# A change to a kernel

A Trainium2 kernel in raw Bass. Each change is traced through the code before it is run; then its result is given, and at the end why.

## The inputs

From the reference program:

~~~python
D_MODEL = 1024
BATCH = 1
SEQ = 256
DEPTH = 2
HEAD_DIM = 64
N_MIX_HEADS = D_MODEL // HEAD_DIM
CONV_WIDTH = D_MODEL // 4
CONV_GROUPS = CONV_WIDTH // HEAD_DIM
RET_HEADS = (N_MIX_HEADS - CONV_GROUPS) // 2
MOBA_HEADS = N_MIX_HEADS - CONV_GROUPS - RET_HEADS
RET_WIDTH = RET_HEADS * HEAD_DIM
MOBA_WIDTH = MOBA_HEADS * HEAD_DIM
IN_COLS = 4 * RET_WIDTH + 3 * MOBA_WIDTH + 3 * CONV_WIDTH
CONV_K = 3
RET_CHUNK = 128
MOBA_BLOCK = 256
MOBA_TOPK = 3
MOBA_Q_CHUNK = 16
REL_BUCKETS = 32
REL_MAX_DIST = 128
ROPE_BASE = 10000.0
D_FF = 256 * ((8 * D_MODEL // 3 + 255) // 256)
DN_ALPHA = (2.0 * DEPTH) ** 0.25
DN_BETA = (8.0 * DEPTH) ** -0.25
LN_EPS = 1e-5
F32 = jnp.float32
CTX_LEN = 256
GRID_W = 64
N_Q_HEADS = 8
N_KV_HEADS = 2
GQA_GROUP = N_Q_HEADS // N_KV_HEADS
Q_WIDTH = N_Q_HEADS * HEAD_DIM
KV_WIDTH = N_KV_HEADS * HEAD_DIM
CONV_WIDTH_2 = D_MODEL - Q_WIDTH
CONV_KERNEL = 31
IN_COLS_2 = Q_WIDTH + 2 * KV_WIDTH + 2 * CONV_WIDTH_2
Q_BLOCK = 128
def setup_inputs(seed=0):
    out = dict(first_inputs(seed))
    for name, value in second_inputs(seed + 1).items():
        if name != "x":
            out[name + "_2"] = value
    return out
def setup_inputs(seed=0):
    import zlib
    import numpy as np
    out = dict(_drawn_inputs(seed))
    spreads = {}
    factors = {'rel_bias': 3.522,
     'q_gain_2': 8.0,
     'k_gain_2': 8.0,
     'conv_b_2': 3.861,
     'ln_g_2': 4.602,
     'ln_b_2': 5.14,
     'beta_attn_2': 5.265,
     'beta_conv_2': 5.383,
     'final_g_2': 2.825}
    for name, (base, spread) in spreads.items():
        noise = np.random.default_rng([zlib.crc32(name.encode()), seed]).standard_normal(out[name].shape)
        drawn = base * np.exp(spread * noise) if base else spread * noise
        out[name] = __import__('jax').numpy.asarray(drawn.astype(out[name].dtype))
    for name, factor in factors.items():
        out[name] = (out[name] * factor).astype(out[name].dtype)
    return out
~~~

## The kernel

This version passes the check below. Parts that the changes do not touch are left out, as marked.

~~~python
from collections import namedtuple
from contextlib import ExitStack
import concourse.bass as bass
import numpy as np
from concourse import mybir
F32 = mybir.dt.float32
I32 = mybir.dt.int32
U32 = mybir.dt.uint32
ALU = mybir.AluOpType
ACT = mybir.ActivationFunctionType
AX = mybir.AxisListType.X
P = 128
D = 1024
S = 256
TT = S // P
DK = D // P
L = 2
HD = 64
RET_H, MOBA_H = 6, 6
# ... lines 20 to 29 left out
CW2, TAPS2 = 512, 31
# ... lines 31 to 34 left out
EH, EK, TOPK = 8, 128, 16
PICKS = EH * TOPK
# ... lines 37 to 39 left out
RING = 8
BESIDE = RING + TT
# ... lines 42 to 56 left out
ROW_AT, TURNS_TAKEN, LAST_USE = ring_plan(256)
NSCALE = 4
TAP_HEADS = 12
# ... lines 60 to 65 stand in the diff
WS = 4
WCOL = 4096
MODS_N, MODP, MODW = 6, 4, D // 4
# ... lines 69 to 77 left out
PER_LAYER = ("inputs_loaded rows_loaded late_rows_loaded stored groups_done dve_step silu_ready gates_loaded stat_ready "
             "root_ready norm_ready xT_ready cols_ready proj_ready conv_in_ready rot_ready qkT_ready max_ready probs_ready "
             "probsT_ready ret_ready conv_ready conv_read pad_ready diag_ready act_in_ready act_out_ready merged_ready "
             "catT_ready mix_read y_scale_ready y_read h_ready picksT_ready keysT_ready score_read up_read conv_done "
             "gelu_done hidden_ready picks_ready rows_used gelu_ready coef_ready weights_spread scaled_rows_used scale_ready "
             "h_copied sums_added down_read").split()
# ... lines 84 to 91 left out
    def of(self, *name):
        return self.at[name]
class Banks:
    def __init__(self, pe, banks):
        self.pe, self.banks, self.i, self.read_out = pe, banks, 0, {}
    def take(self, sem, value):
        b = self.banks[self.i % len(self.banks)]
        self.i += 1
        self.hold(b, sem, value)
# ... lines 101 to 105 left out
        self.banks, self.i = [x for x in self.in_turn() if x != b], 0
    def put_back(self, b):
        self.banks, self.i = [b] + self.in_turn(), 0
    def hold(self, b, sem, value):
        if b in self.read_out:
            self.pe.wait_ge(*self.read_out[b])
        self.read_out[b] = (sem, value)
# ... lines 113 to 126 left out
def program(nc, A, out):
    with ExitStack() as ctx:
        named = {}
        def sem(name):
            return ctx.enter_context(nc.semaphore(name))
# ... lines 132 to 135 left out
        mod_stored = [sem(f"mod_stored{i}") for i in range(2)]
        row_landed = [sem(f"row_landed{i}") for i in range(BESIDE)]
        pair_landed = [sem(f"pair_landed{i}") for i in range(PLACES)]
        first_loaded = [sem(f"first_loaded{i}") for i in range(WS)]
# ... lines 140 to 146 stand in the diff
        mod_loaded = [sem(f"mod_loaded{i}") for i in range(3)]
        mod_bias_loaded = sem("mod_bias_loaded")
        keys_loaded = sem("keys_loaded")
        up_loaded = [sem(f"up_loaded{i}") for i in range(UPS)]
        down_loaded = [sem(f"down_loaded{i}") for i in range(2)]
        left_used = sem("left_used")
        beside_used = sem("beside_used")
        ctx_loaded = sem("ctx_loaded")
        tables_loaded = sem("tables_loaded")
        final_loaded = sem("final_loaded")
        final_ready = sem("final_ready")
        out_stored = sem("out_stored")
        def layer_signals(which):
            return Signals(weights_loaded=[sem(f"weights_loaded{i}_{which}") for i in range(WS)],
                           **{name: sem(f"{name}_{which}") for name in PER_LAYER})
        layers = [layer_signals(l) for l in range(L)]
        first_and_last = [(one.weights_loaded[0].num, one[-1].num) for one in layers]
        def clear_layer(pool, l):
            pool.sem_clear(range(first_and_last[l][0], first_and_last[l][1] + 1))
            pool.sem_inc(cleared, 1)
        mod_dram = nc.dram_tensor("mod_dram", (L, 2, 6 * D), F32, kind="Internal").ap()
        rel_dram = nc.dram_tensor("rel_dram", (MOBA_H, 2 * S - 1), F32, kind="Internal")
        bias_dram = nc.dram_tensor("bias_dram", (P, MOBA_H * 3 * P), F32, kind="Internal").ap()
# ... lines 170 to 178 left out
        X = sbuf("X", [P, TT, D])
        W = sbuf("W", [P, WS, WCOL])
        XT = sbuf("XT", [P, DK, S])
        CT = sbuf("CT", [P, DK, S])
        ROWS = sbuf("ROWS", [P, RING, D])
        H = sbuf("H", [P, TT, D])
# ... lines 185 to 187 left out
        WGT = sbuf("WGT", [P, TT, PICKS])
        DOT = sbuf("DOT", [P, TT, PICKS])
# ... lines 190 to 196 stand in the diff
        COEF = sbuf("COEF", [P, TT, PICKS])
        BASE = sbuf("BASE", [P, 1])
# ... lines 199 to 203 left out
        PS = ctx.enter_context(nc.psum_tensor("PS", [P, 8, 512], F32))
        x_dram = A["x"].rearrange("o (t p) d -> p (o t) d", p=P)
# ... lines 206 to 209 left out
        def wview(name, l, o, n):
            return A[name][:, D * o:D * (o + n)].rearrange("l (p k n) -> l p k n", p=P, k=DK)[l]
# ... lines 212 to 220 left out
        def transposes(pe, s, banks, groups, name, src, n_k, sem_, base, width=P):
# ... lines 222 to 241 left out
        def first_load(sp, c, layer):
            if layer < L:
                name, n = "w_in", 512
                sp.dma_start(wslot(c, DK, n), wview(name, layer, c * 512, n)).then_inc(first_loaded[c], 16)
            else:
                name, o, n = CHUNKS2[c]
                sp.dma_start(wslot(c, DK, n), wview(name, layer - L, o, n)).then_inc(first_loaded[c], 16)
# ... lines 249 to 253 left out
        def small_rows(sp, l):
# ... lines 255 to 259 left out
            for i, name in enumerate(("ln_g_2", "ln_b_2")):
                sp.dma_start(LNR[:, i, :], A[name].rearrange("(o l) n -> l o n", o=1)[l].to_broadcast([P, CW2])).then_inc(gains_loaded, 16)
        def raw_load(sp, l):
            sp.dma_start(RAW[0:3 * FT, :], A["ffn_conv_w"].rearrange("l k (f p) -> l (k f) p", p=P)[l]).then_inc(raw_loaded, 16)
            sp.dma_start(RAW[3 * FT:3 * FT + 6, :], A["conv_w"].rearrange("l k (f p) -> l (k f) p", p=P)[l]).then_inc(raw_loaded, 16)
# ... lines 265 to 286 left out
        def left_in(engine, i):
            slot = left_slot(i)
            beside = (L * 2 * PICKS - LEFT - 1 - slot) // BESIDE + 1
            engine.wait_ge(row_landed[slot], 16 * (beside + (1 if i < RING else 2 + (i - RING) // (RING - 2))))
# ... lines 291 to 325 left out
        def mod_pe(pe, s, banks, groups, g):
# ... lines 327 to 338 left out
            ins.then_inc(s.groups_done, groups.mark("mod", g))
            groups.at["mod", g, "bank"] = b
        def mod_act(act, s, groups, g):
            act.wait_ge(s.groups_done, groups.of("mod", g))
            if g >= 2:
                act.wait_ge(mod_stored[g % 2], 32 * (g // 2))
            nc.scalar.copy(mod_rows_of(g), PS[:, groups.at["mod", g, "bank"], 0:MODW]).then_inc(mod_read, 1)
            act.wait_ge(mod_read, g + 1)
# ... lines 347 to 358 left out
        def stream_buffers(ph, latent):
# ... lines 360 to 379 left out
            AR = ROWS[:].rearrange("p k d -> p (k d)")
# ... lines 381 to 428 left out
        def stream_pe_in(pe, s, banks, groups, B, beside=None, first=0, turned=0):
            for i, (c, t) in enumerate(PROJ2_ORDER):
# ... lines 431 to 438 left out
                matmul_rows(pe, b, (0, n), lambda k: XT[:, k, t * P:(t + 1) * P],
                            lambda k: wslot(c, DK, n)[:, k, :], DK).then_inc(s.groups_done, groups.mark("proj", c, t))
                groups.at["proj", c, t, "bank"] = b
            for j in range(8):
# ... lines 443 to 446 left out
                matmul_rows(pe, b, (0, S), lambda k: wslot(c, DK, 512)[:, k, (j % 4) * P:(j % 4 + 1) * P],
                            lambda k: XT[:, k, :], DK).then_inc(s.groups_done, groups.mark("u", j))
# ... lines 449 to 454 left out
        def context_mixer_pe(pe, s, banks, groups, B, beside):
# ... lines 456 to 507 left out
            for t in range(TT):
                for c in range(2):
# ... lines 510 to 512 left out
                    matmul_rows(pe, b, (0, 512), lambda k: CT[:, 4 + k, t * P:(t + 1) * P],
                                lambda k: wslot(c, DK, 512)[:, 4 + k, :], 4).then_inc(s.groups_done, groups.mark("y", c, t))
# ... lines 515 to 526 left out
            for t in range(TT):
                for c in range(2):
                    b = banks.take(s.mix_read, t * 2 + c + 1)
                    matmul_rows(pe, b, (0, 512), lambda k: CT[:, k, t * P:(t + 1) * P],
                                lambda k: wslot(c, DK, 512)[:, k, :], 4).then_inc(s.groups_done, groups.mark("mix", c, t))
# ... lines 532 to 540 left out
        def peer_pe(pe, s, banks, groups, B, heads, first=0):
# ... lines 542 to 581 left out
        def latent_mixer_pe(pe, s, banks, groups, B, first):
# ... lines 583 to 631 left out
            def product(name, t, c, sem, value):
# ... lines 633 to 636 left out
                b = banks.take(sem, value)
                matmul_rows(pe, b, (0, 512), lambda k: CT[:, k0 + k, t * P:(t + 1) * P],
                            lambda k: wslot(c, DK, 512)[:, k0 + k, :], 4).then_inc(s.groups_done, groups.mark("product", name, t, c))
# ... lines 640 to 708 left out
        def stream_sp(sp, s, groups, B, l, who, beside=None, first=0, left=False, before=None):
# ... lines 710 to 864 left out
        def latent_mixer_act(act, s, groups, B, left):
# ... lines 866 to 875 left out
            def probs_turned(j):
# ... lines 877 to 879 left out
                nc.scalar.copy(B["PT"][:, j % 2, 0:nk], PS[:, b, 0:nk]).then_inc(s.probsT_ready, 1)
# ... lines 881 to 911 left out
            if left:
                act.wait_ge(s.stored, 16)
            for c in range(2):
                b = bank("product", "O", 0, c)
                nc.scalar.activation(H[:, 0, c * 512:(c + 1) * 512], PS[:, b, :], ACT.Copy, scale=ri[:, 0, 0:1]).then_inc(s.y_read, 1)
# ... lines 917 to 928 left out
            for c in range(2):
                b = bank("product", "Y", 1, c)
                nc.scalar.copy(H[:, 1, c * 512:(c + 1) * 512], PS[:, b, :]).then_inc(s.y_read, 1)
# ... lines 932 to 936 left out
            def second_h():
                act.wait_ge(s.score_read, 2 * heads_up_to(HEADS2, TT - 1, EH))
# ... lines 939 to 950 left out
        def copy_h(s, t):
            nc.scalar.copy(h_of(t), H[:, t, :]).then_inc(s.h_copied, 1)
        def softmax_act(act, s, B, t, h0, h1, searched):
            act.wait_ge(s.act_in_ready, searched)
            e = B["EI"][:, 2 + t, h0 * TOPK:h1 * TOPK]
            nc.scalar.activation(e, e, ACT.Exp).then_inc(s.act_out_ready, 1)
# ... lines 957 to 959 left out
        def stream_pool(pool, s, groups, B, left=False):
            if left:
                for i in range(LEFT):
                    if i >= RING:
                        pool.wait_ge(left_used, i - RING + 3)
# ... lines 965 to 1088 left out
        def context_mixer_dve(dve, s, link, norms, groups, B, SRC):
# ... lines 1090 to 1092 left out
            def conv_norm(step):
# ... lines 1094 to 1104 left out
                else:
                    dve.wait_ge(s.conv_read, TT)
                    link(nc.vector.tensor_tensor(B["Y"], B["Y"], LNR[:, 0:1, :].to_broadcast([P, TT, CW2]), ALU.mult))
                    nc.vector.tensor_tensor(B["Y"], B["Y"], LNR[:, 1:2, :].to_broadcast([P, TT, CW2]), ALU.add).then_inc(s.act_in_ready, 1)
# ... lines 1109 to 1134 left out
            for t in range(TT):
                dve.wait_ge(s.y_read, 2 * t + 2)
                for c in range(2):
                    dve.wait_ge(s.groups_done, groups.of("mix", c, t))
                    cols = slice(c * 512, (c + 1) * 512)
                    nc.vector.scalar_tensor_tensor(H[:, t, cols], PS[:, groups.at["mix", c, t, "bank"], :], o_scale[:, t:t + 1],
                                                   H[:, t, cols], ALU.mult, ALU.add).then_inc(s.mix_read, 1)
                dve.wait_ge(s.mix_read, 2 * t + 2)
                link(nc.vector.tensor_tensor(H[:, t, :], H[:, t, :], B["ROW"][0], ALU.mult))
                nc.vector.tensor_tensor(SRC[:, t, :], SRC[:, t, :], H[:, t, :], ALU.add).then_inc(s.merged_ready, 1)
# ... lines 1145 to 1147 left out
                nc.vector.tensor_tensor(H[:, t, :], H[:, t, :], B["ROW"][1], ALU.add).then_inc(s.h_ready, 1)
        def latent_mixer_dve(dve, s, link, norms, groups, B, SRC):
# ... lines 1150 to 1176 left out
            def add_product(name, t, c, scale):
# ... lines 1178 to 1180 left out
                nc.vector.scalar_tensor_tensor(H[:, t, cols], PS[:, groups.at["product", name, t, c, "bank"], :], scale,
                                               H[:, t, cols], ALU.mult, ALU.add).then_inc(s.mix_read, 1)
            def onto_x(t):
                nc.vector.tensor_tensor(SRC[:, t, :], SRC[:, t, :], H[:, t, :], ALU.add).then_inc(s.merged_ready, 1)
# ... lines 1185 to 1188 left out
            def shifted_h(t):
                nc.vector.tensor_tensor(H[:, t, :], H[:, t, :], B["ROW"][1], ALU.add).then_inc(s.h_ready, 1)
# ... lines 1191 to 1239 left out
        def search_for(dve, s, link, B, heads, latent, silus):
# ... lines 1241 to 1253 left out
            def search_keys(t, h0, h1):
                dve.wait_ge(s.score_read, 2 * heads_up_to(heads, t, h1))
# ... lines 1256 to 1355 left out
        with ExitStack() as ph:
            BC = stream_buffers(ph, False)
            CX = sbuf("CX", [P, TT, D], at=ph)
            of_context = Groups()
            AR = ROWS[:].rearrange("p k d -> p (k d)")
            ACCF, HF = (x[:].rearrange("p t d -> p (t d)") for x in (ACC, H))
            CTF, CXF = CT[:].rearrange("p k s -> p (k s)"), CX[:].rearrange("p t d -> p (t d)")
            PIECES = {FRONT: [AR[:, 0:2 * D], AR[:, 2 * D:4 * D], AR[:, 4 * D:6 * D], BC["QKT"][:]],
                      SECOND: [AR[:, 6 * D:8 * D], HF, KV[:], ACCF], TAIL: [CTF, BC["QKT"][:], ACCF, CXF]}
            VF, EIF = (BC[name][:].rearrange("p t n -> p (t n)") for name in ("V", "EI"))
            SCR = BC["BV"][:].rearrange("p h k -> p (h k)")[0:16, :]
            SCS = BC["TF"][:].rearrange("p g k -> p (g k)")[0:16, 0:P]
            REL = BC["TV"][:].rearrange("p g k -> p (g k)")[0:REL_BUCKETS + 1, 0:MOBA_H]
            BUCK = EIF[0:REL_BUCKETS + 1, 0:2 * S - 1]
            RELT = VF[0:MOBA_H, 0:2 * S - 1]
            NB = 3 * P
            HANK = [AR[:, 6 * D + h * NB:6 * D + (h + 1) * NB] for h in range(5)] + [BC["PROJ2"][:, D:D + NB]]
            of_setup = Groups()
            BIAS_BEHIND = 8
            def setup_pe(pe, banks):
# ... lines 1376 to 1384 left out
                nc.tensor.matmul(PS[0:MOBA_H, b, 0:2 * S - 1], REL, BUCK, start=True, stop=True).then_inc(s.groups_done, groups.mark("rel"))
# ... lines 1386 to 1389 left out
            def bias_pe(pe, banks):
                s, groups = layers[0], of_setup
                pe.wait_ge(s.late_rows_loaded, 12 * 16)
                for h in range(MOBA_H):
# ... lines 1394 to 1399 stand in the diff
                        src = bass.AP(rel_dram, h * (2 * S - 1) + first, [[1, P], [1, n]])
                        sp.dma_start(HANK[h][:, o:o + n], src).then_inc(layers[0].late_rows_loaded, 16)
            def bias_act(act):
                s, groups = layers[0], of_setup
                for h in range(MOBA_H):
# ... lines 1405 to 1412 stand in the diff
                sp.dma_start(SCR[8:16, :], A["c_ctx_2"].rearrange("(k p) -> k p", p=P)).then_inc(s.inputs_loaded, 16)
                sp.dma_start(C[:], A["consts"]).then_inc(consts_loaded, 16)
                for g in range(MOD_SETUP):
                    mod_bias(sp, g)
                sp.dma_start(CX[:], ctx_dram).then_inc(ctx_loaded, 16)
                for g in range(MOD_SETUP):
                    mod_load(sp, g)
# ... lines 1420 to 1425 stand in the diff
            def setup_act(act):
                s, groups = layers[0], of_setup
# ... lines 1428 to 1432 left out
                nc.scalar.copy(RELT, PS[0:MOBA_H, groups.at["rel", "bank"], 0:2 * S - 1]).then_inc(s.proj_ready, 1)
                act.wait_ge(s.proj_ready, 1)
                act.dma_start(rel_dram.ap(), RELT).then_inc(s.stored, 16)
# ... lines 1436 to 1439 left out
            def setup_dve(dve):
# ... lines 1441 to 1443 left out
                link(nc.vector.memset(SC, 0.0))
# ... lines 1445 to 1449 left out
                nc.vector.tensor_copy(SC[:, :, 0:2], PS[:, groups.at["sc", "bank"], 0:16].rearrange("p (w k) -> p k w", w=2)).then_inc(s.cols_ready, 1)
            def context_pe_cols(pe, banks):
                s, groups = layers[1], of_context
# ... lines 1453 to 1459 left out
                for g in range(MOD_SETUP):
                    pe.wait_ge(mod_read, g + 1)
# ... lines 1462 to 1466 left out
            def context_dve_cols(dve):
# ... lines 1468 to 1473 left out
                nc.vector.tensor_copy(BC["COLC"][:].rearrange("p j n -> p (j n)"), PS[:, groups.at["cols", "bank"], 0:136]).then_inc(s.cols_ready, 1)
# ... lines 1475 to 1489 left out
            def context_sp(sp):
                s, groups = layers[1], of_context
                setup_sp(sp)
                def beside(late_chunk, gates):
# ... lines 1494 to 1497 left out
                    sp.wait_ge(s.groups_done, groups.of("mod", 2))
                    mod_bias(sp, 3)
                    sp.wait_ge(s.groups_done, groups.of("mod", 3))
# ... lines 1501 to 1503 left out
                    sp.wait_ge(s.groups_done, groups.of("mod", 4))
# ... lines 1505 to 1509 left out
                stream_sp(sp, s, groups, BC, 0, 1, beside, first=1)
# ... lines 1511 to 1515 left out
                sp.dma_start(cx_dram, CXF).then_inc(s.stored, 16)
                sp.wait_ge(s.h_ready, TT)
                mod_load_piece(sp, 6, 2)
                sp.wait_ge(s.stored, 16)
                mod_load_piece(sp, 6, 3)
                sp.wait_ge(s.groups_done, groups.of("mod", 5))
                mod_bias(sp, 6)
                mod_load(sp, 7)
# ... lines 1524 to 1530 stand in the diff
                sp.wait_ge(s.groups_done, groups.of("mod", 6))
                mod_bias(sp, 7)
                mod_load(sp, 9)
                sp.wait_ge(s.groups_done, groups.of("mod", 7))
                mod_bias(sp, 8)
                mod_load(sp, 10)
                sp.wait_ge(s.groups_done, groups.of("mod", 8))
                mod_bias(sp, 9)
                mod_load(sp, 11)
                sp.wait_ge(s.groups_done, groups.of("mod", 9))
                mod_bias(sp, 10)
                sp.wait_ge(s.groups_done, groups.of("mod", 10))
# ... lines 1543 to 1554 stand in the diff
                    mod_act(act, s, groups, MOD_SETUP + i)
                setup_act(act)
                stream_act_in(act, s, groups, BC, S, beside, rooted=TT)
# ... lines 1558 to 1568 stand in the diff
                setup_dve(dve)
                dve.wait_ge(consts_loaded, 16)
                dve.wait_ge(ctx_loaded, 16)
# ... lines 1572 to 1576 left out
                for t in range(TT):
                    stream_dve_norm(dve, s, norms, BC, CX, t)
                context_dve_cols(dve)
                dve.wait_ge(layers[0].stored, 16)
                stream_dve_in(dve, s, link, norms, groups, BC, CX, 0, False, 0, turned=TT)
                context_mixer_dve(dve, s, link, norms, groups, BC, CX)
                search_keys, search_pairs, softmax_tail = search_for(dve, s, link, BC, HEADS, False, 1)
                for t in range(TT):
                    for h0, h1 in HEADS[t]:
                        search_keys(t, h0, h1)
                    search_pairs(t, 0, EH)
                for t in range(TT):
                    softmax_tail(t, 0, EH, t)
            def context_pool(pool):
                s, groups = layers[1], of_context
                pool.wait_ge(consts_loaded, 16)
                stream_pool(pool, s, groups, BC)
        with ExitStack() as ph:
            PROJ = sbuf("PROJ1", [P, TT, QKV1], at=ph)
            DEC = sbuf("DEC", [P, RET_H, 3 * P], at=ph)
            BIAS = G[:].rearrange("p (h n) -> p h n", h=MOBA_H)
# ... lines 1598 to 1602 left out
            SUM = sbuf("SUM1", [P, 2, 2 * MOBA_H], at=ph)
# ... lines 1604 to 1626 left out
            def up_half(i, half):
                s, o = (2 + half, 2) if i % UPS == 0 else (UPS - 1 - i % UPS, 2 * half)
                return W[:, s, o * D:o * D + DK * 2 * P].rearrange("p (k n) -> p k n", k=DK)
            PROJ_CH = [(o, min(512, QKV1 - o)) for o in range(0, QKV1, 512)]
            CONV_CH = [(QKV1, 512), (QKV1 + 512, 256)]
# ... lines 1632 to 1637 stand in the diff
            PROJ_ORDER = [(c, t) for t in range(TT) for c in range(3)] + [(c, t) for c in range(3, NPC) for t in range(TT)]
            TURNS = {0: 0, 2: 1}
            of_first = [Groups() for _ in range(L)]
            def first_pe(pe):
                for l in range(L):
                    s, groups = layers[l], of_first[l]
                    banks = Banks(pe, [0, 1, 2, 3])
                    if l == 0:
# ... lines 1646 to 1652 stand in the diff
                    b = banks.take(s.cols_ready, 1)
                    nc.tensor.transpose(PS[:, b, 0:3 * FT + 6], RAW[:], ident[0:3 * FT + 6, 0:3 * FT + 6]).then_inc(
                        s.groups_done, groups.mark("cols"))
                    for i, (c, t) in enumerate(PROJ_ORDER):
                        n = PROJ_CH[c][1]
                        if i in TURNS:
# ... lines 1659 to 1661 left out
                            for j in range(2):
                                b = banks.take(s.xT_ready, u * 2 + j + 1)
                                for k in range(4):
                                    o = (4 * j + k) * P
                                    ins = nc.tensor.transpose(PS[:, b, k * P:(k + 1) * P], X[:, u, o:o + P], ident)
# ... lines 1667 to 1673 left out
                        matmul_rows(pe, b, (0, n), lambda k: XT[:, k, t * P:(t + 1) * P],
                                    lambda k: wslot(c % WS, DK, n)[:, k, :], DK).then_inc(
                            s.groups_done, groups.mark("proj", c, t))
                        groups.at["proj", c, t, "bank"] = b
                    for j in range(6):
# ... lines 1679 to 1683 left out
                        matmul_rows(pe, b, (0, S), lambda k: wslot(c % WS, DK, n)[:, k, (j % 4) * P:(j % 4 + 1) * P],
                                    lambda k: XT[:, k, :], DK).then_inc(s.groups_done, groups.mark("u", j))
# ... lines 1686 to 1743 left out
                    for t in range(TT):
                        for c in range(2):
# ... lines 1746 to 1748 left out
                            matmul_rows(pe, b, (0, 512), lambda k: CT[:, k, t * P:(t + 1) * P],
                                        lambda k: wslot(c, DK, 512)[:, k, :], DK).then_inc(
                                s.groups_done, groups.mark("mix", c, t))
                            groups.at["mix", c, t, "bank"] = b
                    for t in range(TT):
# ... lines 1754 to 1761 left out
                        if t == 1:
                            pe.wait_ge(beside_used, 2 * PICKS * l + EARLY + TURNED + (RET_H + MOBA_H) * PER_HEAD + LATE)
# ... lines 1764 to 1795 left out
            def first_sp(sp):
                for l in range(L):
                    s, groups = layers[l], of_first[l]
                    if l == 0:
                        sp.wait_ge(cleared, 1)
                        sp.wait_ge(layers[1].act_out_ready, 1 + TT)
                        sp.wait_ge(layers[1].weights_spread, TT)
                    else:
                        sp.wait_ge(cleared, 2)
                        sp.wait_ge(layers[0].stored, 16)
                    def load(c):
                        name, o, n = ("w_in", *IN_CH[c]) if c < 8 else ("w_out", (c - 8) * 512, 512)
# ... lines 1808 to 1813 stand in the diff
                        sp.wait_ge(s.groups_done, groups.of(*last[c - 4]))
                        load(c)
                        if c == 4 and l + 1 < L:
                            raw_load(sp, l + 1)
                    up_v = A["w_up"].rearrange("l (f h p k n) -> l f h p k n", h=2, p=P, k=DK, n=2 * P)[l]
# ... lines 1819 to 1829 left out
                    sp.wait_ge(s.groups_done, groups.of("ms", MOBA_H - 1))
# ... lines 1831 to 1833 left out
                    if l == L - 1:
                        sp.wait_ge(s.act_in_ready, MOBA_H)
# ... lines 1836 to 1856 left out
                    if l == 0:
                        sp.wait_ge(beside_used, 2 * PICKS)
                        sp.dma_start(cs_dram[l], PROD[:]).then_inc(s.stored, 16)
            def first_act(act):
# ... lines 1861 to 1863 left out
                def x_turned(l, t):
                    for j in range(2):
                        b = bank(l, "xT", t, j)
                        nc.scalar.copy(XT[:, 4 * j:4 * j + 4, t * P:(t + 1) * P], PS[:, b, :].rearrange("p (k s) -> p k s", k=4)
                                       ).then_inc(layers[l].xT_ready, 1)
# ... lines 1869 to 1881 stand in the diff
                            x_turned(l, TURNS[i])
                        o, n = PROJ_CH[c]
                        b = bank(l, "proj", c, t)
                        nc.scalar.copy(PROJ[:, t, o:o + n], PS[:, b, 0:n]).then_inc(s.proj_ready, 1)
                        if l and i == 0:
                            h_in_psum(l)
                    for j in range(6):
                        b = bank(l, "u", j)
                        nc.scalar.copy(CONV[:, j, :], PS[:, b, 0:S]).then_inc(s.conv_in_ready, 1)
# ... lines 1891 to 1893 left out
                    for j in range(3):
                        b = bank(l, "mqk", j)
                        nc.scalar.copy(MT(2 * j), PS[:, b, 0:S])
                        nc.scalar.copy(MT(2 * j + 1), PS[:, b, S:2 * S]).then_inc(s.qkT_ready, 1)
                    for j in range(3):
                        b = bank(l, "rqk", j)
                        nc.scalar.copy(RT[:, 2 * j:2 * j + 2, :].rearrange("p k s -> p (k s)"), PS[:, b, :]).then_inc(s.qkT_ready, 1)
                    root(act, s, TT * RET_H, 0, 1.0 / HD, 0)
                    for i in range(MOBA_H):
# ... lines 1903 to 1905 left out
                        nc.scalar.activation(PR[:, i % 2, P:3 * P], PR[:, i % 2, P:3 * P], ACT.Exp, bias=NM[:, 2 * i + 1:2 * i + 2],
                                             accum_out=SUM[:, 0, MOBA_H + i:MOBA_H + i + 1]).then_inc(s.probs_ready, 1)
                    for name, k0 in (("yT", 0), ("oT", 3)):
                        for j in range(2):
                            b = bank(l, name, j)
                            n = 2 - j
                            nc.scalar.copy(CT[:, k0 + 2 * j:k0 + 2 * j + n, :].rearrange("p k s -> p (k s)"), PS[:, b, 0:n * S]).then_inc(s.catT_ready, 1)
                    for t in range(TT):
                        root(act, s, 1, 1 + t, 1.0, 0)
                    for t in range(TT):
                        for j in range(2):
                            b = bank(l, "x1T", t, j)
                            nc.scalar.copy(XT[:, 4 * j:4 * j + 4, t * P:(t + 1) * P], PS[:, b, :].rearrange("p (k s) -> p k s", k=4)
                                           ).then_inc(s.xT_ready, 1)
                    def hidden(i, r):
                        act.wait_ge(s.groups_done, of_first[l].of("up", i, 0))
                        act.wait_ge(s.conv_done, max(i, 1))
                        nc.scalar.copy(APAD[:, r, :, 2:2 + S], PS[:, 2 * r, :].rearrange("p (j s) -> p j s", j=2)).then_inc(s.up_read, 1)
                        act.wait_ge(s.conv_done, i + 2)
                        nc.scalar.activation(HC[:, r], HC[:, r], ACT.Gelu).then_inc(s.gelu_done, 1)
                    for i in range(PAIRS):
                        if i == len(DOTS) - 1:
                            act.wait_ge(beside_used, 2 * PICKS * l + PICKS)
                            nc.scalar.activation(DOT[:, 0, :], DOT[:, 0, :], ACT.Gelu).then_inc(s.gelu_ready, 1)
                        hidden(i, i % 2)
                    for t in range(TT):
                        root(act, s, 1, 3 + t, 1.0, 0)
                        if t == 0 and l + 1 < L:
                            act.wait_ge(cleared, 2)
# ... lines 1935 to 1937 left out
            def first_dve(dve):
                def columns(l):
                    dve.wait_ge(layers[l].groups_done, of_first[l].of("cols"))
                    nc.vector.tensor_copy(COLS[:], PS[:, 0, 0:3 * FT + 6]).then_inc(layers[l].cols_ready, 1)
                for l in range(L):
                    s, groups = layers[l], of_first[l]
                    link = dve_chain(dve, s)
# ... lines 1945 to 1951 stand in the diff
                            beside_in(dve, l, m)
                            nc.vector.tensor_tensor_reduce(beside_slot(l, m), beside_slot(l, m), h, 1.0, 0.0, ALU.mult, ALU.add,
                                                           DOT[:, 0, m:m + 1]).then_inc(beside_used, 1)
                        taken["dots"] += n
                    def sums(n):
                        for m in range(taken["sums"], taken["sums"] + n):
                            slot, coef, total = beside_slot(l, PICKS + m), COEF[:, 0, m:m + 1], H[:, 0, :] if l else PROD[:]
# ... lines 1959 to 1962 left out
                                dve.wait_ge(beside_used, 2 * PICKS * l + PICKS + m)
                                nc.vector.scalar_tensor_tensor(total, slot, coef, total, ALU.mult, ALU.add).then_inc(beside_used, 1)
# ... lines 1965 to 1971 stand in the diff
                    qr = QROT.rearrange("p t (h d) -> p t h d", h=12)
                    for half, (f1, f2, op) in enumerate(((cos, sin, ALU.subtract), (sin, cos, ALU.add))):
# ... lines 1974 to 1979 left out
                    dots(TURNED, in_psum)
# ... lines 1981 to 2041 left out
                    dve.wait_ge(s.groups_done, groups.of("pv", MOBA_H - 1))
# ... lines 2043 to 2046 left out
                    def norm(t, halves, i, rows):
# ... lines 2048 to 2059 left out
                        nc.vector.tensor_tensor(X[:, t, :], X[:, t, :], PROJ[:, 1, rows:rows + D], ALU.add).then_inc(s.h_ready, 1)
# ... lines 2061 to 2105 left out
                    for t in range(TT):
                        if t:
                            sums(PICKS - (LEFT if l else 0) - taken["sums"])
# ... lines 2109 to 2112 left out
                        if t == 0 and l + 1 < L:
                            dve.wait_ge(cleared, 2)
                            columns(l + 1)
                        if l + 1 == L:
                            latent_dve_head(dve, t)
            def first_pool(pool):
                for l in range(L):
                    fetches = 2 * PICKS - (LEFT if l else 0)
# ... lines 2121 to 2132 stand in the diff
                                pool.wait_ge(layers[0].stored, 16)
                            clear_layer(pool, 1 - l)
                        if l * 2 * PICKS + n >= BESIDE:
# ... lines 2136 to 2140 left out
        AR = ROWS[:].rearrange("p k d -> p (k d)")
        KX = AR[:, 0:2 * D].rearrange("p (t d) -> p t d", t=TT)
        KS = AR[:, 2 * D:4 * D].rearrange("p (t d) -> p t d", t=TT)
        KGATE = AR[:, 4 * D:5 * D]
        KVS = AR[:, 5 * D:5 * D + TT * 2 * KVW].rearrange("p (t n) -> p t n", t=TT)
        KD = AR[:, 6 * D:6 * D + TT * 2 * KVW].rearrange("p (t h c d) -> p t h c d", t=TT, h=KVH, c=2)
# ... lines 2147 to 2152 left out
        def keys_pe_rows(pe, s, banks, groups):
            pe.wait_ge(s.norm_ready, 2 * TT)
            transposes(pe, s, banks, groups, "kxT", lambda t, k: KS[:, t, k * P:(k + 1) * P], DK, s.xT_ready, 8)
        def keys_pe_proj(pe, s, banks, groups):
            pe.wait_ge(s.xT_ready, 12)
            for t in range(TT):
                b = banks.take(s.proj_ready, 4 + t + 1)
                matmul_rows(pe, b, (0, 2 * KVW), lambda k: XT[:, k, t * P:(t + 1) * P], lambda k: KW[:, k, :], DK).then_inc(
# ... lines 2161 to 2165 left out
        def keys_sp(sp, s, B):
            sp.wait_ge(s.picks_ready, TT * EH)
            sp.wait_ge(s.stored, 16)
# ... lines 2169 to 2182 left out
        def keys_act_proj(act, s, groups):
            for t in range(TT):
                act.wait_ge(s.groups_done, groups.of("kproj", t))
                nc.scalar.copy(KVS[:, t, :], PS[:, groups.at["kproj", t, "bank"], 0:2 * KVW]).then_inc(s.proj_ready, 1)
        def keys_act_turn(act, s, groups, B):
            act.wait_ge(s.groups_done, groups.of("kT", 0))
            nc.scalar.copy(B["KTC"][:, 1], PS[:, groups.at["kT", 0, "bank"], :].rearrange("p (k s) -> p k s", k=KVH)).then_inc(s.qkT_ready, 1)
# ... lines 2190 to 2230 left out
        with ExitStack() as ph:
# ... lines 2232 to 2235 left out
            def latent_pe(pe):
                for l in range(L):
                    s, groups = layers[l], of_layer[l]
                    if l == 0:
                        pe.wait_ge(cleared, 3)
# ... lines 2241 to 2251 left out
                    for n in range(TT * PICKS):
# ... lines 2253 to 2268 left out
                        if l + 1 < L and n == NEXT_COLS:
                            ahead = Banks(pe, [2, 3, 4, 5])
                            ahead.read_out = dict(banks.read_out)
                            pe.wait_ge(cleared, 4)
# ... lines 2273 to 2283 left out
            def latent_sp(sp):
                for l in range(L):
# ... lines 2286 to 2291 left out
                    sp.wait_ge(cleared, 3 + l)
# ... lines 2293 to 2305 left out
                for t in range(TT):
                    sp.wait_ge(final_ready, t + 1)
                    sp.dma_start(out_dram[:, t, :], X[:, t, :]).then_inc(out_stored, 16)
                sp.wait_ge(out_stored, 16 * TT)
            def latent_act_head(act):
                act.wait_ge(cleared, 3)
                stream_act_head(act, layers[0], of_layer[0], B, 0)
            def latent_act(act):
                for l in range(L):
# ... lines 2315 to 2321 left out
                    for n in range(TT * PICKS):
# ... lines 2323 to 2337 left out
                        if l + 1 < L and n == NEXT_ROOT:
                            act.wait_ge(cleared, 4)
# ... lines 2340 to 2346 left out
                        nc.scalar.activation(DOT[:, t, one], DOT[:, t, one], ACT.Gelu).then_inc(s.gelu_ready, 1)
                        act.wait_ge(s.weights_spread, group_of(n) + 1)
                        act.wait_ge(s.gelu_ready, n + 1)
                        nc.scalar.activation(COEF[:, t, one], DOT[:, t, one], ACT.Copy, scale=WGT[:, t, one]).then_inc(s.coef_ready, 1)
# ... lines 2351 to 2356 left out
            def latent_dve_head(dve, t):
                if t == 0:
                    dve.wait_ge(cleared, 3)
# ... lines 2360 to 2368 left out
            def latent_dve(dve):
                def final(t):
# ... lines 2371 to 2373 left out
                    nc.vector.scalar_tensor_tensor(X[:, t, :], X[:, t, :], r[:, 0:1], FG[:], ALU.mult, ALU.mult).then_inc(final_ready, 1)
                for l in range(L):
# ... lines 2376 to 2383 left out
                    def onto_stream(t):
# ... lines 2385 to 2388 left out
                        nc.vector.tensor_tensor(X[:, t, :], X[:, t, :], ACC[:, t, :], ALU.add).then_inc(s.sums_added, 1)
# ... lines 2390 to 2393 left out
                    for n in range(TT * PICKS):
                        t, m = divmod(n, PICKS)
                        if m == 0:
                            dve.wait_ge(s.h_copied, t + 1)
# ... lines 2398 to 2414 left out
                        if l + 1 < L and n == NEXT_STAT:
                            dve.wait_ge(cleared, 4)
# ... lines 2417 to 2515 left out
def chunked(given):
    w = {n: by_chunk(given[n], [512] * (given[n].shape[-1] // 512)) for n in ("w_out", "w_o_2", "peer_wq_2")}
    mod = given["w_mod_2"].reshape(L, DK, P, MODS_N, MODP, MODW)
# ... lines 2519 to 2547 left out
~~~

## The check

Each version is built for the chip and then run in the instruction-level simulator with its race detector on. The run must end, and the outputs must be finite and agree with the reference within bounds. A version can fail by a data race, a semaphore race, a deadlock, NaN or inf, wrong values, a read of memory that it has not written, or a refusal by the build. The simulator fills memory that was never written with NaN and refuses most reads of bytes that still belong to an earlier tile.

## Change 1, to the kernel above

~~~diff
--- before.py
+++ after.py
@@ -60,6 +60,7 @@
 def taps_at(i):
     return range(TAPS2 * i // TAP_HEADS, TAPS2 * (i + 1) // TAP_HEADS)
 LEFT = 26
+SC_AT = 2 * HD + P + 3 * CW2
 LEFT_FIRST, LEFT_SECOND = 5, 8
 FOUND = [(0, 0, 1), (0, 1, 2)] + [(t, 2 * q, 2 * q + 2) for t in range(TT) for q in range(4) if t + q]
 UPS = 3
@@ -140,7 +141,7 @@
         raw_loaded = sem("raw_loaded")
         small_loaded = sem("small_loaded")
         gains_loaded = sem("gains_loaded")
-        x_loaded = sem("x_loaded")
+        bias_stored = sem("bias_stored")
         cleared = sem("cleared")
         consts_loaded = sem("consts_loaded")
         mod_read = sem("mod_read")
@@ -190,7 +191,7 @@
         ONE = sbuf("ONE", [1, 32])
         G = sbuf("G", [P, MOBA_H * 3 * P])
         RAW = sbuf("RAW", [3 * FT + 6, P])
-        SC = DOT[:].rearrange("p t n -> p (t n)").rearrange("p (k m) -> p k m", k=DK)
+        SC = G[:, SC_AT:SC_AT + DK * 32].rearrange("p (k m) -> p k m", k=DK)
         XF = X[:].rearrange("p t d -> p (t d)")
         MODB = XF[0:1, 0:D]
         MODS = XF[:, D:D + 2 * MODW].rearrange("p (i n) -> p i n", i=2)
@@ -1394,6 +1395,8 @@
                     b = banks.take(s.score_read, h + 1)
                     nc.tensor.matmul(PS[:, b, 0:NB], flip, HANK[h], start=True, stop=True).then_inc(s.groups_done, groups.mark("bias", h))
                     groups.at["bias", h, "bank"] = b
+                pe.wait_ge(s.score_read, MOBA_H)
+                banks.read_out.clear()
             def bias_sp(sp):
                 for h in range(MOBA_H):
                     for first, n, o in ((P, P, 0), (0, 2 * P, P)):
@@ -1405,8 +1408,8 @@
                     act.wait_ge(s.groups_done, groups.of("bias", h))
                     nc.scalar.copy(HANK[h], PS[:, groups.at["bias", h, "bank"], 0:NB]).then_inc(s.score_read, 1)
                 act.wait_ge(s.score_read, MOBA_H)
-                act.dma_start(bias_dram[:, 0:5 * NB], AR[:, 6 * D:6 * D + 5 * NB]).then_inc(s.stored, 16)
-                act.dma_start(bias_dram[:, 5 * NB:6 * NB], HANK[5]).then_inc(s.stored, 16)
+                act.dma_start(bias_dram[:, 0:5 * NB], AR[:, 6 * D:6 * D + 5 * NB]).then_inc(bias_stored, 16)
+                act.dma_start(bias_dram[:, 5 * NB:6 * NB], HANK[5]).then_inc(bias_stored, 16)
             def setup_sp(sp):
                 s = layers[0]
                 sp.dma_start(SCR[0:8, :], A["c_2"].rearrange("o (k p) -> (o k) p", p=P)).then_inc(s.inputs_loaded, 16)
@@ -1420,6 +1423,7 @@
                 small_rows(sp, 0)
                 for c in range(WS):
                     first_load(sp, c, L)
+                raw_load(sp, 0)
                 sp.wait_ge(s.groups_done, of_setup.of("mod", MOD_SETUP - 1))
                 mod_bias(sp, MOD_SETUP)
                 mod_load(sp, MOD_SETUP)
@@ -1524,7 +1528,7 @@
                 sp.wait_ge(s.groups_done, groups.of("pq", TT - 1, 1))
                 mod_load(sp, 8)
                 mod_stored_to(sp, 5)
-                sp.dma_start(X[:], x_dram).then_inc(x_loaded, 16)
+                sp.dma_start(X[:], x_dram).then_inc(ctx_loaded, 16)
                 sp.wait_ge(s.groups_done, groups.of("ps", TT - 1, 1, 1))
                 sp.wait_ge(layers[0].stored, 16)
                 bias_sp(sp)
@@ -1543,12 +1547,12 @@
                 mod_bias(sp, 11)
                 for c in (0, 1):
                     first_load(sp, c, 0)
-                sp.wait_ge(layers[0].stored, 3 * 16)
-                raw_load(sp, 0)
                 sp.wait_ge(s.groups_done, groups.of("mod", 11))
                 for c in (2, 3):
                     first_load(sp, c, 0)
                 mod_stored_to(sp, 11)
+            def first_h_in_psum(act, l):
+                nc.scalar.copy(PS[:, 6:8, :].rearrange("p n d -> p (n d)"), H[:, l, :]).then_inc(layers[l].h_copied, 1)
             def context_act(act):
                 s, groups = layers[1], of_context
                 def beside(i):
@@ -1558,11 +1562,15 @@
                 act.wait_ge(consts_loaded, 16)
                 context_mixer_act(act, s, groups, BC, beside)
                 for g in range(MOD_BESIDE, L * MODS_N):
+                    if g == L * MODS_N - 2:
+                        for t in range(TT):
+                            softmax_act(act, s, BC, t, 0, EH, 1 + t + 1)
+                    if g == L * MODS_N - 1:
+                        act.wait_ge(cleared, 1)
+                        first_h_in_psum(act, 0)
                     mod_act(act, s, groups, g)
                     if g == BIAS_BEHIND:
                         bias_act(act)
-                for t in range(TT):
-                    softmax_act(act, s, BC, t, 0, EH, 1 + t + 1)
                 mod_stored_to(act, L * MODS_N - 1)
             def context_dve(dve):
                 s, groups = layers[1], of_context
@@ -1632,6 +1640,7 @@
             IN_CH = PROJ_CH + CONV_CH
             NPC = len(PROJ_CH)
             EARLY, TURNED, PER_HEAD, LATE = 42, 6, 2, 24
+            BEFORE_COLUMNS = 6
             DOTS = [8, 12, 12]
             SUMS = [[15] * 8, [13] * 3 + [12] * 5]
             BEHIND = 2
@@ -1646,7 +1655,8 @@
                         pe.wait_ge(cleared, 1)
                         pe.wait_ge(layers[1].act_out_ready, 1 + TT)
                         pe.wait_ge(layers[1].weights_spread, TT)
-                        pe.wait_ge(x_loaded, 16)
+                        pe.wait_ge(mod_read, L * MODS_N)
+                        pe.wait_ge(ctx_loaded, 2 * 16)
                     else:
                         pe.wait_ge(cleared, 2)
                     pe.wait_ge(raw_loaded, 16 * 2 * (l + 1))
@@ -1808,6 +1818,7 @@
                         sp.dma_start(wslot(c % WS, DK, n), wview(name, l, o, n)).then_inc(s.weights_loaded[c % WS], 16)
                     last = [("proj", c, 1) for c in range(NPC)]
                     if l == 0:
+                        sp.wait_ge(bias_stored, 2 * 16)
                         sp.dma_start(DEC[:].rearrange("p h n -> p (h n)"), A["decay"]).then_inc(tables_loaded, 16)
                         sp.dma_start(G[:], bias_dram).then_inc(tables_loaded, 16)
                     for c in range(4, 10):
@@ -1869,13 +1880,12 @@
                 def h_in_psum(l):
                     if l:
                         act.wait_ge(layers[l - 1].down_read, 2 * TT)
-                    nc.scalar.copy(PS[:, 6:8, :].rearrange("p n d -> p (n d)"), H[:, l, :]).then_inc(layers[l].h_copied, 1)
+                    first_h_in_psum(act, l)
                 for l in range(L):
                     s = layers[l]
                     if l == 0:
                         act.wait_ge(cleared, 1)
                         act.wait_ge(layers[1].weights_spread, TT)
-                        h_in_psum(l)
                         x_turned(l, 0)
                     for i, (c, t) in enumerate(PROJ_ORDER):
                         if i in TURNS and TURNS[i]:
@@ -1945,7 +1955,6 @@
                     if l == 0:
                         dve.wait_ge(cleared, 1)
                         nc.vector.tensor_scalar(ALPHAI[:], ident, ALPHA, None, ALU.mult)
-                        columns(l)
                     taken = {"dots": 0, "sums": 0}
                     def dots(n, h):
                         for m in range(taken["dots"], taken["dots"] + n):
@@ -1965,7 +1974,10 @@
                         taken["sums"] += n
                     in_psum = PS[:, 6:8, :].rearrange("p n d -> p (n d)")
                     dve.wait_ge(s.h_copied, 1)
-                    dots(EARLY, in_psum)
+                    if l == 0:
+                        dots(BEFORE_COLUMNS, in_psum)
+                        columns(l)
+                    dots(EARLY - taken["dots"], in_psum)
                     dve.wait_ge(s.proj_ready, TT * NPC)
                     cos, sin = (angles(c).to_broadcast([P, TT, 12, 32]) for c in (C_COS1, C_SIN1))
                     qk = PROJ[:, :, 0:2 * RW].rearrange("p t (h d) -> p t h d", h=12)
@@ -2121,12 +2133,13 @@
                     for n in range(fetches):
                         if l == 0 and n == 2:
                             pool.wait_ge(raw_loaded, 16 * 2)
-                            pool.wait_ge(layers[1].groups_done, of_context.of("mod", L * MODS_N - 1))
+                            pool.wait_ge(layers[1].groups_done, of_context.of("mod", 9))
+                            pool.wait_ge(mod_read, 10)
                             clear_layer(pool, 0)
                         if l == 0 and n in (0, 2):
                             pool.wait_ge(layers[1].picks_ready, 1 + n // 2)
-                        if l == 0 and n == RING:
-                            pool.wait_ge(layers[1].groups_done, of_context.of("mod", 9))
+                        if l == 0 and n == 6:
+                            pool.wait_ge(bias_stored, 2 * 16)
                         if n == PICKS + 40:
                             pool.wait_ge(layers[l].groups_done, of_first[l].of("mix", 1, TT - 1))
                             if l:
~~~

### Trace

1. The hunks, in the diff's order.
 - `SC_AT = 2 * HD + P + 3 * CW2` is a new constant.
 - `x_loaded` goes and `bias_stored` comes.
 - `SC` moves from `DOT` to `G`.
 - `bias_pe` gains a wait on `s.score_read` and a `read_out.clear()`.
 - The two bias stores signal `bias_stored` instead of `layers[0].stored`.
 - `raw_load(sp, 0)` moves to setup.
 - The load of `X` signals `ctx_loaded`.
 - The wait `layers[0].stored, 3 * 16` goes.
 - `first_h_in_psum` writes PSUM banks 6 and 7 before `mod_act` 11. The softmaxes move before `mod_act` 10.
 - `BEFORE_COLUMNS = 6` is new, and `columns(0)` comes after six dots.
 - `first_pe` waits on `mod_read` 12 and `ctx_loaded` 32.
 - `first_sp` waits on `bias_stored` 32 before DEC and G.
 - Pool clears layer 0 after mod 9 and `mod_read` 10. Its wait at `n == RING` goes, and one on `bias_stored` appears at `n == 6`.

2. Size of `SC`. `SC_AT` is 128 + 128 + 1536 = 1792, and `SC` takes 8 * 32 = 256 columns, so 1792 to 2047. `G` has 6 * 384 = 2304. It fits with no growth. The users of G below 1792 are in left-out lines; the formula reads as the sum of their widths.

3. Lifetime of `SC`. The setup memset and copy write it, and the mod matmuls read it up to mod 11. The next printed writer is `sp.dma_start(G[:], bias_dram)`. The same sync queue has already executed `sp.wait_ge(s.groups_done, groups.of("mod", 11))`. Closed. Leaving DOT is needed, because the dots now write DOT while mod 11 may still run.

4. `ctx_loaded` with two producers. Can the 16 of CX be met by the load of X? DVE waits for 16 before normalising CX. The load of X is issued after `pq` groups that depend on that norm, so DVE has already passed. `first_pe` asks for 32, which is both loads. Closed.

5. `bias_pe`. Its holds name `layers[0].score_read`, which is about to be cleared. The wait for 6 and the `clear()` remove those holds. Act increments `score_read` after `mod_act` 8 in order, so that earlier act reads are finished. The exact place of `bias_pe` in the tensor queue is left out.

6. Clearing layer 0 early. Which waits on layer 0 might still be open? `late_rows_loaded` is passed by the tensor engine for 192 before the bias matmuls. `score_read` is passed by act before `mod_act` 9, which `pool.wait_ge(mod_read, 10)` covers. `stored` now receives only the rel store, which sync and DVE passed earlier. The bias stores no longer touch a cleared semaphore. The printed waits and increments close this.

7. Deadlock. Act waits for `cleared` 1 before `mod_act` 11. The clear needs `raw_loaded` 32, mod 9, `mod_read` 10 and a first picks signal. None needs mod 11. The softmaxes before `mod_act` 10 need DVE's search, which follows scores that act has already read. `dots(6)` needs rows 0 to 5 and `h_copied`, and all come before `n == 6` and before `columns`. The tensor engine can run its cols transpose after `mod_read` 12. No cycle.

8. Counts. Layer 0 takes 6 and then 42 - 6 = 36 dots. Layer 1 takes 42 - 0. `h_copied` receives one copy per layer. These agree.

9. PSUM banks 6 and 7. When act copies H there, `mod_act` 10 is finished and only mod 11 can be running. Its bank comes from a bank list that is left out, so no collision follows from the printed lines. The new `pe.wait_ge(mod_read, 12)` protects banks 0 to 3 of the first layer.

10. Mod weights and rows. Mod 10 must be done before sync loads chunks 0 and 1, and mod 11 before chunks 2 and 3, so these two appear to sit in W. Row slots 8 and 9 used to wait for mod 9 at `n == 8`. The clear at `n == 2` now waits for mod 9 on the same pool queue. Closed. Slots 6 and 7 hold HANK 0 to 4 (6D to 6D + 1920), and `n == 6` waits for both bias stores. Closed for these five.

11. The sixth piece: `HANK[5]` is `BC["PROJ2"][:, D:D+NB]`, columns 1024 to 1407 of a context buffer. It is read by `act.dma_start(bias_dram[:, 5 * NB:6 * NB], HANK[5])`. Which wait held off a new owner of those bytes? Before the change it was `stored 3 * 16`, then `raw_load`, then pool's wait on `raw_loaded`, then `cleared`, and every first-layer engine waits for `cleared`. With `raw_load` in setup, that chain no longer contains the stores.

12. The new waits on `bias_stored` are two: sync before DEC, and pool at `n == 6`. Do they reach act's first write of `PROJ`? Act does `nc.scalar.copy(PROJ[:, t, o:o + n], ...)` after the proj matmuls. Those of chunks 0 to 3 need X, XT, `raw_loaded`, `mod_read`, `cleared`, and W chunks 0 to 3. These chunks are loaded in `context_sp`, before sync's wait on `bias_stored`. Bank 0 additionally needs `cols_ready`, which follows six dots on rows 0 to 5, before pool's wait. Nothing there contains `bias_stored`.

13. Does queue order help? Act issued the store earlier on its own queue, but issue is not completion. The Trainium skill's DMA page says that the completion semaphore is the ordering an author has. Later act stores of mod rows do not prove this one complete either.

14. Overlap. `PROJ1` is the first buffer of its phase, 2 * 2688 = 5376 columns, opened after the context phase's `ph` closes. `PROJ2` comes from `stream_buffers(ph, False)`, called first in the context phase. If it is allocated there near the start, its columns 1024 to 1407 lie under `PROJ[:, 0, 1024:1408]`, which chunk 2 of t = 0 writes. The allocation line is left out, so the overlap is likely, not proved. A place under DEC or under later-written buffers would be covered by sync's wait.

15. Weighing. Semaphore clearing, counts, SC and row slots all close. The fault that stands out is the lost order between the `HANK[5]` store and the first layer's writes over the context phase's memory. DMA read against act write would be reported as a data race. The second risk is mod 11's bank against banks 6 and 7, also a race. The forecast is a data race, with a fair chance of passing if PROJ2 lies elsewhere.

Verdict before the run: it fails with a data race (chance of passing: 42 in 100).

### Result

The version passed the check. It also gave the right result on a Trainium2 chip.

## Why change 1 passed

A near version failed with a data race:

~~~text
PsumBankConflict: PSUM bank conflict (core 0): PE WRITE(PS) and the earlier Activation READ(PS) both use PSUM bank 2, partitions 0-31, and nothing orders them: the earlier instruction is Activation instruction #152 and engine PE is only synchronized with Activation instructions through #151.
Prior Instruction I-7326 : ACT TensorCopy wait:S[mod_stored0]>=160 out=[dt.float32@V_set:[[512, 128], [1, 256]]] in=[dt.float32@PS_set+1024:[[4096, 128], [1, 256]]]  update:S[mod_read]++1
[cut]
~~~

From that version to this one:

~~~diff
--- before.py
+++ after.py
@@ -1656,4 +1656,5 @@
                         pe.wait_ge(layers[1].act_out_ready, 1 + TT)
                         pe.wait_ge(layers[1].weights_spread, TT)
+                        pe.wait_ge(mod_read, L * MODS_N)
                         pe.wait_ge(ctx_loaded, 2 * 16)
                     else:
@@ -1818,6 +1819,6 @@
                     last = [("proj", c, 1) for c in range(NPC)]
                     if l == 0:
+                        sp.wait_ge(bias_stored, 2 * 16)
                         sp.dma_start(DEC[:].rearrange("p h n -> p (h n)"), A["decay"]).then_inc(tables_loaded, 16)
-                        sp.wait_ge(bias_stored, 2 * 16)
                         sp.dma_start(G[:], bias_dram).then_inc(tables_loaded, 16)
                     for c in range(4, 10):
~~~

The near version breaks at the handover of PSUM banks from the mod matmuls to the first layer. `first_pe` starts a fresh `Banks(pe, [0, 1, 2, 3])`, which holds no earlier reads.

In the old kernel the softmaxes followed every `mod_act` on the Activation engine, so `pe.wait_ge(layers[1].act_out_ready, 1 + TT)` also implied that all twelve mod reads were finished. The change moves the softmaxes before `mod_act` 10, and that wait then covers neither read 10 nor read 11.

The near version shows this. Its earlier access waits for `mod_stored0` at 160 = 32 * (10 // 2), which is `mod_act` 10. It reads 256 columns from element offset 1024, which is bank 2. The message calls the tensor engine's write to that bank unordered.

The added `pe.wait_ge(mod_read, L * MODS_N)` needs 12, which comes only after the last mod read. The rule comes from the message and the Trainium skill's PSUM page: two engines on one bank and quadrant must be kept apart by synchronisation.

The near version differs also in the place of the `bias_stored` wait relative to the DEC load. Its message says nothing about that wait, and no run shown here tests it alone.

The trace in hindsight. Steps 14 and 15 made the forecast wrong. Steps 11 to 13 found no `bias_stored` wait before `nc.scalar.copy(PROJ[:, t, o:o + n], ...)`, and the printed lines bear that out. Step 14 then called it likely, from the order of the calls alone, that `PROJ2` sits under `PROJ1`, and step 15 forecast a race on that. For the `HANK[5]` store and act's copy into `PROJ`, both in SBUF, a missing order is a race only where the bytes coincide, so the printed code supported a question and no finding. The pass under the race detector does not show such a conflict; the actual addresses are not shown.

The printed waits do protect the other load: sync waits for `bias_stored` 32 before DEC and before G.

Step 9 did name the deciding line, but said only that it protects banks 0 to 3. It did not say that moving `softmax_act` took mod reads 10 and 11 out of what `act_out_ready` implies, which the diff shows.

Step 6 covered Activation's use of `score_read`, but left the tensor engine's new wait on it unordered with the clear in its own argument.

To carry over. When work on one engine is moved ahead of other work, check each wait on its signal in other engines for what it used to imply, and above all for PSUM banks handed to a fresh allocator with no recorded reads.
